# A change to a kernel

A Trainium2 kernel in Tile for eight cores. Each change is traced through the code before it is run; then its result is given, and at the end why.

## The inputs

From the reference program:

~~~python
D_MODEL = 1024
BATCH = 1
SEQ = 2048
DEPTH = 2
GRID_W = 64
CTX_LEN = 256
BRANCH_W = D_MODEL // 4
D_MIX = 4 * BRANCH_W
MLA_V_DIM = 64
MLA_HEADS = BRANCH_W // MLA_V_DIM
MLA_NOPE_DIM = 64
MLA_ROPE_DIM = 32
MLA_QK_DIM = MLA_NOPE_DIM + MLA_ROPE_DIM
MLA_Q_RANK = 192
MLA_KV_RANK = 128
GQA_HEAD_DIM = 64
GQA_HEADS = BRANCH_W // GQA_HEAD_DIM
GQA_KV_HEADS = GQA_HEADS // 2
CHUNK = 128
CM_GROUPS = 4
CM_GDIM = BRANCH_W // CM_GROUPS
FNET_GROUPS = 4
Q_BLOCK = 128
ROPE_THETA = 10000.0
EPS = 1e-6
IN_SPLITS = (
    MLA_Q_RANK, MLA_KV_RANK, MLA_ROPE_DIM, BRANCH_W,
    GQA_HEADS * GQA_HEAD_DIM, GQA_KV_HEADS * GQA_HEAD_DIM, GQA_KV_HEADS * GQA_HEAD_DIM, BRANCH_W,
    BRANCH_W, BRANCH_W, BRANCH_W,
    BRANCH_W, BRANCH_W,
)
IN_WIDTH = sum(IN_SPLITS)
SPLIT_IDX = tuple(sum(IN_SPLITS[: i + 1]) for i in range(len(IN_SPLITS) - 1))
kernel_name = "hybrid_parallel_groups_mla_gqa_gmlp_fnet_dit"
_drawn_inputs = setup_float32
def setup_float32(seed: int = 0) -> dict:
    key = jax.random.key(0)
    ks = jax.random.split(key, 24)
    f32 = jnp.float32
    def nrm(k, shape, scale):
        return jax.random.normal(k, shape, f32) * scale
    def gain(k, shape):
        return 1.0 + 0.02 * jax.random.normal(k, shape, f32)
    L, D = DEPTH, D_MODEL
    return {
        "x": nrm(ks[0], (BATCH, SEQ, D), 1.0),
        "c": nrm(ks[1], (BATCH, D), 1.0),
        "ctx": nrm(ks[2], (BATCH, CTX_LEN, D), 1.0),
        "c_ctx": nrm(ks[3], (D,), 1.0),
        "norm_g": gain(ks[4], (L, D)),
        "w_mod": nrm(ks[5], (L, D, 3 * D), 0.5 * D ** -0.5),
        "b_mod": nrm(ks[6], (L, 3 * D), 0.02),
        "w_in": nrm(ks[7], (L, D, IN_WIDTH), D ** -0.5),
        "mla_q_norm": gain(ks[8], (L, MLA_Q_RANK)),
        "mla_w_uq": nrm(ks[9], (L, MLA_Q_RANK, MLA_HEADS * MLA_QK_DIM), MLA_Q_RANK ** -0.5),
        "mla_kv_norm": gain(ks[10], (L, MLA_KV_RANK)),
        "mla_w_ukv": nrm(ks[11], (L, MLA_KV_RANK, MLA_HEADS * (MLA_NOPE_DIM + MLA_V_DIM)), MLA_KV_RANK ** -0.5),
        "mla_qn": gain(ks[12], (L, MLA_QK_DIM)),
        "mla_kn": gain(ks[13], (L, MLA_QK_DIM)),
        "gqa_qn": gain(ks[14], (L, GQA_HEAD_DIM)),
        "gqa_kn": gain(ks[15], (L, GQA_HEAD_DIM)),
        "cm_ln_g": gain(ks[16], (L, BRANCH_W)),
        "cm_ln_b": nrm(ks[17], (L, BRANCH_W), 0.02),
        "cm_w_s": nrm(ks[18], (L, CM_GROUPS, CHUNK, CHUNK), CHUNK ** -0.5),
        "cm_b_s": gain(ks[19], (L, CM_GROUPS, CHUNK)),
        "fnet_w": nrm(ks[20], (L, BRANCH_W, BRANCH_W), BRANCH_W ** -0.5),
        "w_out": nrm(ks[21], (L, D_MIX, D), D_MIX ** -0.5),
    }
def setup_float32(seed=0):
    import zlib
    import numpy as np
    out = dict(_drawn_inputs(seed))
    spreads = {}
    factors = {'ctx': 8.0,
     'c_ctx': 8.0,
     'norm_g': 7.781,
     'b_mod': 2.866,
     'mla_q_norm': 21.376,
     'mla_w_uq': 5.269,
     'mla_kv_norm': 24.051,
     'mla_qn': 8.0,
     'mla_kn': 8.0,
     'gqa_qn': 8.0,
     'gqa_kn': 8.0,
     'cm_ln_g': 8.0,
     'cm_ln_b': 8.0,
     'cm_b_s': 8.0}
    for name, (base, spread) in spreads.items():
        noise = np.random.default_rng([zlib.crc32(name.encode()), seed]).standard_normal(out[name].shape)
        drawn = base * np.exp(spread * noise) if base else spread * noise
        out[name] = __import__('jax').numpy.asarray(drawn.astype(out[name].dtype))
    for name, factor in factors.items():
        out[name] = (out[name] * factor).astype(out[name].dtype)
    return out
def setup_inputs():
    return {k: jnp.asarray(v).astype(jnp.bfloat16) for k, v in setup_float32(0).items()}
~~~

## The kernel

This version passes the check below. Parts that the changes do not touch are left out, as marked.

~~~python
import contextlib
import numpy as np
import ml_dtypes
import concourse.bass as bass
from concourse import mybir
BF = mybir.dt.bfloat16
F32 = mybir.dt.float32
HF = mybir.dt.float16
ALU = mybir.AluOpType
ACTF = mybir.ActivationFunctionType
AX = mybir.AxisListType
EPS = 1e-6
AXES = ("core_a", "core_b", "hbm")
GRP = [list(range(8))]
NT = 288
VW = 646
# ... lines 17 to 32 left out
def _consts():
    off, parts = {}, []
    pos = 0
    def add(name, a):
# ... lines 37 to 77 left out
    cc = np.kron(np.eye(2), np.cos(ang)) * (0.5 / 8)
# ... lines 79 to 82 left out
def _rope_tabs():
    def tab(d, pos):
# ... lines 85 to 105 left out
def _dft_tabs():
# ... lines 107 to 111 left out
    for r in range(8):
# ... lines 113 to 118 left out
        outc[r, :, :, 0] = np.cos(a).transpose(1, 0, 2) / 16
        outc[r, :, :, 1] = np.sin(a).transpose(1, 0, 2) / 16
    return _bf(out.reshape(8, 128, 8192)), _bf(outc.reshape(8, 128, 128))
def kernel(tc, ins, outs):
    nc = tc.nc
    ins = {k: v[tuple(slice(None) for _ in v.shape)] for k, v in ins.items()}
    cb_np, off, ncb = _consts()
    tm_np, tg_np = _rope_tabs()
    df_np, dfc_np = _dft_tabs()
    cb_d = nc.inline_tensor(cb_np, name="cb")
    tm_d = nc.inline_tensor(tm_np, name="tabm")
# ... lines 130 to 136 stand in the diff
    lnsc_d = nc.inline_tensor(ln_np, name="lnsc")
    def D(t):
        return t[:] if not isinstance(t, bass.AP) else t
    with (
        tc.sbuf_pool(name="cst", bufs=1) as cst,
        tc.psum_pool(name="ps", bufs=1) as ps,
        contextlib.ExitStack() as es,
    ):
        st_es = contextlib.ExitStack()
        st = st_es.enter_context(tc.sbuf_pool(name="st", bufs=1))
        pid = nc.sync.partition_id()
        dma = nc.sync.dma_start
        def A(name="a"):
# ... lines 150 to 166 stand in the diff
        dma(out=vr[38:40, 0:96], in_=ins["mla_qn"][:, :])
        dma(out=vr[40:42, 0:96], in_=ins["mla_kn"][:, :])
# ... lines 169 to 189 stand in the diff
                if nm == "w0":
                    u = cst.tile([128, 2, 384], BF, name=f"wuq_{l}", tag="wuq")
                    dma(out=u[:, 0, :], in_=ins["mla_w_uq"][l, 0:128, :])
                    dma(out=u[0:64, 1, :], in_=ins["mla_w_uq"][l, 128:192, :])
                    W["uq"] = u
# ... lines 195 to 240 stand in the diff
        qm = cst.tile([128, 4, NT], HF, name="qm")
# ... lines 242 to 295 stand in the diff
            for kk in range(2):
                k = 2 * k2 + kk
                for h in range(2):
                    nc.tensor.transpose(out=tpx[:, kk, h * 128 : h * 128 + 128], in_=xin[:, h, k * 128 : k * 128 + 128], identity=ident)
                nc.tensor.transpose(out=tpx[:, kk, 256:288], in_=cin[:, k * 128 : k * 128 + 128], identity=C("ident", 32, 32))
            if k2 % 2:
# ... lines 302 to 329 stand in the diff
            def gcol(i, n=128, lo=0):
                return vc_[lo:n, i : i + 1]
            sm = 96.0 ** -0.5
            sg = 64.0 ** -0.5
# ... lines 334 to 347 stand in the diff
                sq = wk.tile([128, 4, NT], BF, name="sq", tag="sq", bufs=2)
                nc.scalar.activation(sq[:], xT[:, s_, :], ACTF.Square)
                for k in range(4 * q4, 4 * q4 + 4):
                    nc.tensor.matmul(ssx[:, 0:NT], lhsT=ones, rhs=sq[:, k % 4, :], start=k == 0, stop=k == 7)
            rx = wk.tile([128, NT], F32, name="rx", tag="rx", bufs=1)
            nc.scalar.activation(rx[:], ssx[:, 0:NT], ACTF.Ln, bias=EPS, scale=1.0 / 1024)
            nc.scalar.activation(rx[:], rx[:], ACTF.Exp, scale=-0.5)
            hx = wk.tile([128, 8, NT], HF, name="hx", tag="hx", bufs=1)
            for k in range(8):
                tx = wk.tile([128, NT], F32, name="tx", tag="tx", bufs=2)
                nc.vector.tensor_mul(tx[:], xT[:, k, :], rx[:])
                Ax, sx = Amod[:, l, 0, k : k + 1], modc[:, l, k, 0:1]
# ... lines 360 to 368 stand in the diff
            TOK = [(0, 128), (128, 128), (256, 32)]
            pkv = A()
            proj(pkv[:, 0:NT], W["w0"], 192, 128)
            sqkv = wk.tile([128, NT], BF, name="sqkv", tag="sqs")
            nc.scalar.activation(sqkv[:], pkv[:, 0:NT], ACTF.Square)
            pk2 = MM()
            proj(pk2[:, 0:NT], W["w1"], 256, 128)
            pcr = MM()
            proj(pcr[0:64, 512 : 512 + NT], W["w0"], 128, 64)
            proj(pcr[64:96, 512 : 512 + NT], W["w0"], 320, 32)
# ... lines 379 to 390 left out
            nc.vector.tensor_copy(cqs[:, 0, 0:NQ], pcr[:, 0:NQ])
            nc.vector.tensor_copy(cqs[0:64, 1, 0:NQ], pcr[0:64, 512 : 512 + NQ])
            nc.scalar.activation(sqcq[:, 0, 0:NQ], cqs[:, 0, 0:NQ], ACTF.Square)
            nc.scalar.activation(sqcq[0:64, 1, 0:NQ], cqs[0:64, 1, 0:NQ], ACTF.Square)
            def head_norm(groups, rh, n):
                sst = ps.tile([128, 512], F32, name="psv", tag="pv", bufs=1)
                nmm = sum(g["m"] for g in groups)
                i = 0
# ... lines 399 to 435 stand in the diff
                    for j in range(2):
                        h = h0 + j
                        nc.tensor.matmul(p[0:64, j * 512 : j * 512 + NT], lhsT=W["ukv"][:, h * 128 : h * 128 + 64], rhs=ckvn[:], start=True, stop=True)
                        nc.tensor.matmul(p[64:96, j * 512 : j * 512 + NT], lhsT=cb[64:96, off["ident"] + 64 : off["ident"] + 96], rhs=kr[64:96, :], start=True, stop=True)
                    return p[0:96, :].rearrange("p (m t) -> p m t", m=2)[:, :, 0:NT]
# ... lines 441 to 456 stand in the diff
            )
            v1w = W["ukv"][:].rearrange("p (h c) -> p h c", h=4)[:, :, 64:128]
            for ti, (t0, tn) in enumerate(TOK):
                p = A()
                nf = 256
                for k in range(8):
                    nc.tensor.matmul(p[0:tn, 256:384], lhsT=hx[:, k, t0 : t0 + tn], rhs=W["w1"][:, k, 384:512], start=k == 0, stop=k == 7)
                nc.tensor.matmul(p[0:tn, 0:256], lhsT=ckvn[:, t0 : t0 + tn], rhs=v1w, start=True, stop=True)
                dst = xv[:, ti, 0:390] if ti < 2 else xc[:, 0:390]
                nc.vector.tensor_copy(dst.rearrange("p (h c) -> p h c", c=65)[:, :, 0:64], p[0:tn, 0:384].rearrange("p (h c) -> p h c", c=64))
                if ti < 2 or not last:
                    pf = A()
                    for k in range(8):
                        nc.tensor.matmul(pf[0:tn, 0:256], lhsT=hx[:, k, t0 : t0 + tn], rhs=W["w2"][:, k, :], start=k == 0, stop=k == 7)
                    dst = xv[:, ti, 390:646] if ti < 2 else xc[:, 390:646]
# ... lines 472 to 475 left out
            for ti, (t0, tn) in enumerate(TOK):
                if ti == 2 and last:
                    continue
                p = A()
                for k in range(8):
                    nc.tensor.matmul(p[0:tn, 0:256], lhsT=hx[:, k, t0 : t0 + tn], rhs=W["w4"][:, k, 512:768], start=k == 0, stop=k == 7)
                st = wk.tile([128, 6], F32, name="st", tag="st")
                nc.vector.bn_stats(st[0:tn, :], p[0:tn, 0:256])
                nc.vector.bn_aggr(mv[0:tn, ti, :], st[0:tn, :])
                nc.scalar.activation(rs[0:tn, ti : ti + 1], mv[0:tn, ti, 1:2], ACTF.Ln, bias=EPS)
                nc.scalar.activation(rs[0:tn, ti : ti + 1], rs[0:tn, ti : ti + 1], ACTF.Exp, scale=-0.5)
# ... lines 487 to 503 stand in the diff
            for i in range(4):
                nc.gpsimd.dma_start(out=vcx[32 * i : 32 * i + 32, :, :], in_=Call[:].rearrange("p (n i) c -> p n i c", i=4)[:, :, i, :])
            sscq = A()
            nc.tensor.matmul(sscq[:, 0:NQ], lhsT=ones, rhs=sqcq[:, 0, 0:NQ], start=True, stop=False)
            nc.tensor.matmul(sscq[:, 0:NQ], lhsT=C("ones", 128, 64), rhs=sqcq[0:64, 1, 0:NQ], start=False, stop=True)
            rcq = wk.tile([128, NT], F32, name="rcq", tag="rkv", bufs=1)
            nc.scalar.activation(rcq[:, 0:NQ], sscq[:, 0:NQ], ACTF.Ln, bias=EPS, scale=1.0 / 192)
            nc.scalar.activation(rcq[:, 0:NQ], rcq[:, 0:NQ], ACTF.Exp, scale=-0.5)
            cqn = wk.tile([128, 2, NT], HF, name="cqn", tag="cqn", bufs=1)
            nc.vector.scalar_tensor_tensor(out=cqn[:, 0, 0:NQ], in0=cqs[:, 0, 0:NQ], scalar=gcol(34 + l), in1=rcq[:, 0:NQ], op0=ALU.mult, op1=ALU.mult)
# ... lines 514 to 517 left out
            def mk_q1(h0):
                def f():
                    p = MM()
                    for j in range(2):
                        h = h0 + j
                        nc.tensor.matmul(p[0:96, j * 512 : j * 512 + NQ], lhsT=W["uq"][:, 0, h * 96 : h * 96 + 96], rhs=cqn[:, 0, 0:NQ], start=True, stop=False)
                        nc.tensor.matmul(p[0:96, j * 512 : j * 512 + NQ], lhsT=W["uq"][0:64, 1, h * 96 : h * 96 + 96], rhs=cqn[0:64, 1, 0:NQ], start=False, stop=True)
                    return p[0:96, :].rearrange("p (m t) -> p m t", m=2)[:, :, 0:NQ]
                return f
            def mk_q2():
                p = MM()
                for j in range(2):
                    proj(p[:, j * 512 : j * 512 + NQ], W["w1"], 128 * j, 128, NQ)
# ... lines 531 to 547 stand in the diff
            )
            G = wk.tile([128, 8, NT], BF, name="G", tag="G", bufs=1)
            uT = wk.tile([128, 2, NT], BF, name="uT", tag="uT", bufs=1)
            for gi, (wn, c0) in enumerate((("w3", 0), ("w4", 0), ("w4", 768), ("w5", 0))):
                for j in range(2):
                    p = A()
                    proj(p[:, 0:NQ], W[wn], c0 + 128 * j, 128, NQ)
                    th = wk.tile([128, NT], BF, name="th", tag="us")
                    nc.scalar.activation(th[:, 0:NQ], p[:, 0:NQ], ACTF.Tanh, scale=0.5)
                    nc.vector.scalar_tensor_tensor(out=G[:, 2 * gi + j, 0:NQ], in0=th[:, 0:NQ], scalar=1.0, in1=p[:, 0:NQ], op0=ALU.add, op1=ALU.mult)
            for j in range(2):
                p = A()
# ... lines 560 to 565 stand in the diff
                    for gg in range(2):
                        g = 2 * j + gg
                        o = p[64 * gg : 64 * gg + 64, half * 128 : half * 128 + 128]
                        nc.tensor.matmul(o, lhsT=vn[:, half, g * 64 : g * 64 + 64], rhs=wsT[:, l * 4 + g, :], start=True, stop=False)
# ... lines 570 to 576 stand in the diff
                nc.tensor.matmul(p[:, 0:256], lhsT=C("cc", 128), rhs=W["fw"][:, i, :], start=True, stop=True)
                nc.tensor.matmul(p[:, 256:512], lhsT=C("sc", 128), rhs=W["fw"][:, i, :], start=True, stop=True)
                nc.vector.tensor_copy(M12[:, i, :, :], p[:].rearrange("p (a c) -> p a c", a=2))
            def vx(kt):
                R, half = kt // 2, kt % 2
                return Vall[:, R, half * VW : half * VW + VW]
            def kvh(h):
                return h if h < 4 else 4 + (h - 4) // 2
            def k_pass2(h, kt):
                if kt < 16:
                    R, half = kt // 2, kt % 2
# ... lines 588 to 599 left out
            att = wk.tile([128, 2, 512], BF, name="att", tag="att", bufs=1)
            def p1(h, c):
# ... lines 602 to 610 left out
                else:
# ... lines 612 to 615 left out
                    P = 96 if h < 4 else 64
                    nc.vector.tensor_reduce(nmz[:, 2 * (h // 4) + h % 2, :, P], mx[:], axis=AX.X, op=ALU.max, negate=True)
            def row(h):
                q, P = qa(h)
# ... lines 620 to 623 left out
            def p2(h, c):
                q, _ = qa(h)
                m = 4 if c < 4 else 2
                pt = wk.tile([128, 4, 256], BF, name="pt", tag="pt", bufs=4)
# ... lines 628 to 632 left out
            def pv(h, c):
                pt = pts.pop((h, c))
# ... lines 635 to 681 left out
            if not last:
                for hb in range(2):
                    p = A()
                    for i in range(4):
                        h = 4 * hb + i
                        q, P = qa(h)
                        nc.tensor.matmul(p[32 * i : 32 * i + 32, 0:256], lhsT=q[:, 256:288], rhs=Kc[:, kvh(h), :], start=True, stop=True)
                    nm = wk.tile([128, 1], HF, name="nmc", tag="nm")
                    nc.vector.tensor_reduce(nm[:], p[:, 0:256], axis=AX.X, op=ALU.max, negate=True)
                    rowp = A()
                    P = 96 if hb == 0 else 64
                    nc.tensor.matmul(rowp[P : P + 1, 0:128], lhsT=nm[:], rhs=ident, start=True, stop=True)
                    dst = (qm if hb == 0 else qg)[P : P + 1, :, 256:288]
                    nc.vector.tensor_copy(dst, rowp[P : P + 1, 0:128].rearrange("p (h t) -> p h t", h=4))
                p = A()
                for h in range(8):
                    q, P = qa(h)
# ... lines 699 to 715 left out
                for i in range(4):
                    nc.tensor.transpose(out=tpc[:, i, :], in_=attc[:, i * 128 : i * 128 + 128], identity=C("ident", 32, 32))
                nc.vector.tensor_mul(yT[:, 0:4, 256:288], tpc[:], G[:, 0:4, 256:288])
                for j in range(2):
                    p = A()
                    for gg in range(2):
                        g = 2 * j + gg
                        o = p[64 * gg : 64 * gg + 64, 0:32]
                        for n in range(2):
                            nc.tensor.matmul(o, lhsT=vcx[:, n, VW + g * 64 : VW + 64 + g * 64], rhs=wsTn[:, n, g, :], start=n == 0, stop=False)
# ... lines 726 to 732 stand in the diff
                    for kt in range(2):
                        nc.tensor.matmul(p[:, 0:64], lhsT=vcx[:, kt, 390 + ct * 128 : 518 + ct * 128], rhs=dfc[:, kt, :], start=kt == 0, stop=kt == 1)
                    nc.vector.tensor_copy(ABc[:, ct, :], p[:, 0:64])
                for j in range(2):
                    p = A()
# ... lines 738 to 745 left out
            if last:
                xo = wk.tile([128, 8, 256], BF, name="xo", tag="hx", bufs=1)
            for d in range(8):
                p = A()
                for k in range(8):
                    nc.tensor.matmul(p[:, 0:NQ], lhsT=wo[:, k, d * 128 : d * 128 + 128], rhs=yT[:, k, 0:NQ], start=k == 0, stop=k == 7)
                gtx = modc[:, l, 16 + d, 0:1]
                dst = xo[:, d, :] if last else xT[:, d, 0:256]
                nc.vector.scalar_tensor_tensor(out=dst, in0=p[:, 0:256], scalar=gtx, in1=xT[:, d, 0:256], op0=ALU.mult, op1=ALU.add)
                if not last:
# ... lines 756 to 762 stand in the diff
            tpo = ps.tile([128, 8, 128], BF, name="pso", tag="a", bufs=3)
            for d in range(8):
                nc.tensor.transpose(out=tpo[:, d, :], in_=xo[:, d, h * 128 : h * 128 + 128], identity=ident)
            nc.vector.tensor_copy(xtm[:, h, :], tpo[:].rearrange("p a b -> p (a b)"))
        ov = outs[0][0].rearrange("(r h p) d -> p r h d", r=8, h=2)
        oall = [cst.tile([128, 8, 1024], BF, name="oall0", tag="Kall"), cst.tile([128, 8, 1024], BF, name="oall1", tag="Vall")]
        with tc.collective(replica_groups=GRP, shared_outs=[o[:] for o in oall], sems=2) as cc:
            for h in range(2):
                inc = cc.remote_dma_broadcast_einops(oall[h][:], xtm[:, h, :], remote_sem=cc.sems[h], repeat="R p f -> S p R f")
                cc.wait_inc(cc.sems[h], inc, acquire=[oall[h][:]])
# ... lines 773 to 775 left out
~~~

## The check

Each version is built for the chip and then run in the instruction-level simulator with its race detector on. The run must end, and the outputs must be finite and agree with the reference within bounds. A version can fail by a data race, a semaphore race, a deadlock, NaN or inf, wrong values, a read of memory that it has not written, or a refusal by the build. The simulator fills memory that was never written with NaN and refuses most reads of bytes that still belong to an earlier tile. Tile gives a tile its slot at its first write; tiles of one tag take their slots in the order in which the code first writes them, while other ready work may be reordered; a deadlock over slots is found when the kernel is built.

## Change 1, to the kernel above

~~~diff
--- before.py
+++ after.py
@@ -130,7 +130,10 @@
     tg_d = nc.inline_tensor(tg_np, name="tabg")
     df_d = nc.inline_tensor(df_np, name="dftx")
     dfc_d = nc.inline_tensor(dfc_np, name="dftc")
-    idf_d = nc.inline_tensor(np.eye(4, dtype=np.float32), name="idf")
+    idf_d = nc.inline_tensor(np.eye(48, dtype=np.float32), name="idf")
+    ki_np = np.zeros((32, 8, 6, NT), np.float16)
+    ki_np[0, :, 0:4] = 1
+    ki_d = nc.inline_tensor(ki_np.reshape(32, 8 * 6 * NT), name="kinit")
     ln_np = np.zeros((8, 1), np.float32)
     ln_np[:4] = 1 / 96.0
     ln_np[4:] = 1 / 64.0
@@ -150,17 +153,27 @@
             return ps.tile([128, 512], F32, name="psa", tag="a", bufs=3)
         def MM():
             return ps.tile([128, 1024], F32, name="psm", tag="mm", bufs=2)
-        vr = st.tile([64, 128], BF, name="vr")
-        nc.vector.memset(vr[:], 0.0)
-        dma(out=vr[0:8, :], in_=ins["c"].rearrange("o (k p) -> (o k) p", p=128))
-        dma(out=vr[8:16, :], in_=ins["c_ctx"].rearrange("(k p) -> k p", p=128))
+        def after(ins_, prev, sync=True):
+            cl = mybir.DependencyClass.Sync if sync else mybir.DependencyClass.NoSync
+            tc.add_manual_dep(ins_.ins, prev.ins.name, mybir.DependencyInfo(cl, mybir.DependencyReason.DATA), reason="order")
+        vc0 = st.tile([16, 128], BF, name="vc0")
+        dma(out=vc0[0:8, :], in_=ins["c"].rearrange("o (k p) -> (o k) p", p=128))
+        dma(out=vc0[8:16, :], in_=ins["c_ctx"].rearrange("(k p) -> k p", p=128))
         cb = cst.tile([128, ncb], BF, name="cbs")
         dma(out=cb[:], in_=cb_d[:])
+        wm = cst.tile([128, 2, 8, 384], BF, name="wm", tag="Vall")
+        dma(out=wm[:, 0], in_=ins["w_mod"][0].rearrange("(k p) c -> p k c", p=128))
+        bm = st.tile([2, 2, 384], BF, name="bm")
+        dma(out=bm[:], in_=ins["b_mod"].partition_broadcast(2))
         xin = st.tile([128, 2, 1024], BF, name="xin")
         dma(out=xin[:], in_=ins["x"][0].rearrange("(h p) d -> p h d", p=128))
         cin = st.tile([32, 1024], BF, name="cin")
         dma(out=cin[:], in_=ins["ctx"][0])
+        vr = st.tile([64, 128], BF, name="vr")
+        nc.vector.memset(vr[:], 0.0)
         dma(out=vr[16:32, :], in_=ins["norm_g"].rearrange("l (k p) -> (l k) p", p=128))
+        idf = cst.tile([48, 48], F32, name="idfs")
+        dma(out=idf[:], in_=idf_d[:])
         dma(out=vr[32:34, :], in_=ins["mla_kv_norm"][:, :])
         dma(out=vr[34:36, :], in_=ins["mla_q_norm"][:, 0:128])
         dma(out=vr[36:38, 0:64], in_=ins["mla_q_norm"][:, 128:192])
@@ -169,21 +182,12 @@
         for o in (0, 64):
             dma(out=vr[42:44, o : o + 64], in_=ins["gqa_qn"][:, :])
             dma(out=vr[44:46, o : o + 64], in_=ins["gqa_kn"][:, :])
-        idf = st.tile([4, 4], F32, name="idfs")
-        dma(out=idf[:], in_=idf_d[:])
-        bm = st.tile([2, 2, 384], BF, name="bm")
-        dma(out=bm[:], in_=ins["b_mod"].partition_broadcast(2))
-        wm = []
-        for l in range(2):
-            w = st.tile([128, 8, 384], BF, name=f"wm{l}")
-            dma(out=w[:], in_=ins["w_mod"][l].rearrange("(k p) c -> p k c", p=128))
-            wm.append(w)
         lnsc = cst.tile([8, 1], F32, name="lnscs")
         dma(out=lnsc[:], in_=lnsc_d[:])
         WG = {"w0": (0, 352), "w1": (608, 512), "w2": (2144, 256), "w3": (352, 256), "w4": (1120, 1024), "w5": (2400, 256)}
-        def load_w(l):
-            W = {}
-            for nm, (c0, n) in WG.items():
+        def load_w(l, names, W):
+            for nm in names:
+                c0, n = WG[nm]
                 w = cst.tile([128, 8, n], BF, name=f"{nm}_{l}", tag=nm)
                 dma(out=w[:], in_=ins["w_in"][l, :, c0 : c0 + n].rearrange("(k p) c -> p k c", p=128))
                 W[nm] = w
@@ -195,46 +199,26 @@
                     u = cst.tile([128, 512], BF, name=f"wukv_{l}", tag="wukv")
                     dma(out=u[:], in_=ins["mla_w_ukv"][l])
                     W["ukv"] = u
+        def load_fw(l, W):
             fw = cst.tile([128, 2, 256], BF, name=f"fw_{l}", tag="fw")
             dma(out=fw[:], in_=ins["fnet_w"][l].rearrange("(k p) c -> p k c", p=128))
             W["fw"] = fw
-            return W
         def load_wo(l):
             wo = cst.tile([128, 8, 1024], BF, name=f"wo_{l}", tag="w4")
             dma(out=wo[:], in_=ins["w_out"][l].rearrange("(k p) c -> p k c", p=128))
             return wo
-        W0 = load_w(0)
-        tabm = cst.tile([96, 2, NT], F32, name="tabms")
-        dma(out=tabm[:], in_=tm_d[bass.ds(pid, 1), :, :].rearrange("o p (a t) -> (o p) a t", a=2))
-        tabg = cst.tile([128, 2, NT], F32, name="tabgs")
-        dma(out=tabg[:], in_=tg_d[bass.ds(pid, 1), :, :].rearrange("o p (a t) -> (o p) a t", a=2))
-        cws = st.tile([128, 8, 128], BF, name="cws")
-        dma(out=cws[:], in_=ins["cm_w_s"].rearrange("l g p q -> p (l g) q"))
-        p0 = (pid % 4) * 32
-        cwc = st.tile([32, 4, 128], BF, name="cwc")
-        dma(out=cwc[:], in_=ins["cm_w_s"][0, :, bass.ds(p0, 32), :].rearrange("g p q -> p g q"))
-        cbs = cst.tile([1, 8, 128], BF, name="cbsr")
-        dma(out=cbs[:], in_=ins["cm_b_s"].rearrange("l g p -> (l g p)").unsqueeze(0).rearrange("o (a p) -> o a p", p=128))
-        cbc = cst.tile([1, 4, 32], BF, name="cbcr")
-        dma(out=cbc[:], in_=ins["cm_b_s"][0:1, :, bass.ds(p0, 32)])
-        lng = cst.tile([128, 2, 256], BF, name="lng")
-        dma(out=lng[:], in_=ins["cm_ln_g"].partition_broadcast(128))
-        lnb = cst.tile([128, 2, 256], BF, name="lnb")
-        dma(out=lnb[:], in_=ins["cm_ln_b"].partition_broadcast(128))
         def load_dfx(i):
             t = cst.tile([128, 4, 512], BF, name="dfxs", tag="dfx", bufs=2)
             dma(out=t[:], in_=df_d[bass.ds(pid, 1), :, i * 2048 : i * 2048 + 2048].rearrange("o p (a t) -> (o p) a t", a=4))
             return t
-        dfc = cst.tile([128, 2, 64], BF, name="dfcs")
-        dma(out=dfc[:], in_=dfc_d[bass.ds(pid, 1), :, :].rearrange("o p (a t) -> (o p) a t", a=2))
         def C(nm, n, p=128, p_lo=0):
             return cb[p_lo:p, off[nm] : off[nm] + n]
         ident = C("ident", 128)
         ones = C("ones", 128)
         nc.scalar.preload_act_table_set("natural_log_exp_and_others")
         Kall = cst.tile([128, 8, 6, NT], HF, name="Kall", tag="Kall")
-        Vall = cst.tile([128, 8, 2 * VW], BF, name="Vall", tag="Vall")
         Call = nc.dram_tensor("Call", [32, 8, VW + 256], BF, kind="Internal")
+        Modd = [nc.dram_tensor(f"Modd{l}", [2, 8, 384], F32, kind="Internal") for l in range(2)]
         xk = cst.tile([96, 6, NT], HF, name="xk")
         xv = cst.tile([128, 2, VW], BF, name="xv")
         xc = cst.tile([32, VW + 256], BF, name="xc")
@@ -242,54 +226,75 @@
         qg = cst.tile([128, 4, NT], HF, name="qg")
         nmz = cst.tile([128, 4, 2, 128], HF, name="nmz")
         rhl = [cst.tile([64, NT], BF, name=f"rhl{i}") for i in range(2)]
-        modall = st.tile([2, 8, 2, 384], F32, name="modall")
         nc.gpsimd.memset(rhl[0][:], 0.0)
         nc.gpsimd.memset(rhl[1][:], 0.0)
         nc.gpsimd.memset(xk[64:96, 4:6, :], 0.0)
         nc.gpsimd.memset(xk[64:65, 4:6, :], 1.0)
-        nc.vector.memset(Kall[96:128, :, :, :], 0.0)
-        nc.vector.memset(Kall[96:97, :, 0:4, :], 1.0)
-        nc.vector.memset(xv[:], 2.0)
-        nc.vector.memset(xc[:], 2.0)
-        nc.vector.memset(qm[96:128, :, :], 0.0)
-        nc.vector.memset(qg[64:128, :, :], 0.0)
-        nc.vector.memset(nmz[:], 0.0)
+        nc.gpsimd.memset(xv[:, :, 0:390].rearrange("p a (h c) -> p a h c", c=65)[:, :, :, 64:65], 2.0)
+        nc.gpsimd.memset(xc[:, 0:390].rearrange("p (h c) -> p h c", c=65)[:, :, 64:65], 2.0)
+        nc.gpsimd.memset(qm[96:128, :, :], 0.0)
+        nc.gpsimd.memset(qg[64:128, :, :], 0.0)
+        nc.gpsimd.memset(nmz[:], 0.0)
         cps = ps.tile([128, 1024], BF, name="psb", tag="a", bufs=3)
-        nc.tensor.transpose(out=cps[:, 0:64], in_=vr[:, :], identity=C("ident", 64, 64))
-        vc_ = cst.tile([128, 64], F32, name="vcols")
-        nc.vector.tensor_copy(vc_[:], cps[:, 0:64])
+        nc.tensor.transpose(out=cps[:, 0:16], in_=vc0[:, :], identity=C("ident", 16, 16))
+        vcc = st.tile([128, 16], F32, name="vcc")
+        nc.vector.tensor_copy(vcc[:], cps[:, 0:16])
         ce = st.tile([128, 16], F32, name="ce")
-        nc.scalar.activation(ce[:], vc_[:, 0:16], ACTF.Exp, scale=-1.0)
+        nc.scalar.activation(ce[:], vcc[:], ACTF.Exp, scale=-1.0)
         nc.vector.tensor_scalar_add(ce[:], ce[:], 1.0)
         nc.vector.reciprocal(ce[:], ce[:])
         cs = st.tile([128, 2, 8], HF, name="cs")
-        nc.vector.tensor_mul(cs[:].rearrange("p a k -> p (a k)"), ce[:], vc_[:, 0:16])
-        mods = st.tile([2, 2, 384], F32, name="mods")
-        for l in range(2):
+        nc.vector.tensor_mul(cs[:].rearrange("p a k -> p (a k)"), ce[:], vcc[:])
+        mods = cst.tile([2, 2, 384], F32, name="mods")
+        modc = cst.tile([128, 2, 24, 2], F32, name="modc")
+        Amod = cst.tile([128, 2, 2, 8], F32, name="Amod")
+        vc_ = cst.tile([128, 64], F32, name="vcols")
+        def mod_vec(l):
             mp = A()
             for k in range(8):
-                nc.tensor.matmul(mp[0:2, 0:384], lhsT=cs[:, :, k], rhs=wm[l][:, k, :], start=k == 0, stop=k == 7)
-            nc.vector.tensor_add(mods[:, l, :], mp[0:2, 0:384], bm[:, l, :])
-        with tc.collective(replica_groups=GRP, shared_outs=[modall[:]], sems=1) as cc:
-            (recv,) = cc.sems
-            inc = cc.remote_dma_broadcast_einops(
-                modall[:].rearrange("p r l c -> p r (l c)"), mods[:].rearrange("p l c -> p (l c)"), remote_sem=recv, repeat="R p f -> S p R f"
-            )
-            cc.wait_inc(recv, inc, acquire=[modall[:]])
-        modc = cst.tile([128, 2, 24, 2], F32, name="modc")
-        tp = A()
-        for l in range(2):
-            for R in range(8):
-                for j in range(3):
-                    o = ((l * 8 + R) * 3 + j) * 2
-                    nc.tensor.transpose(out=tp[:, o : o + 2], in_=modall[:, R, l, j * 128 : j * 128 + 128], identity=idf[0:2, 0:2])
-        nc.vector.tensor_copy(modc[:].rearrange("p a b c -> p (a b c)"), tp[:, 0:96])
-        Amod = cst.tile([128, 2, 2, 8], F32, name="Amod")
-        for l in range(2):
+                nc.tensor.matmul(mp[0:2, 0:384], lhsT=cs[:, :, k], rhs=wm[:, l, k, :], start=k == 0, stop=k == 7)
+            return nc.vector.tensor_add(mods[:, l, :], mp[0:2, 0:384], bm[:, l, :])
+        def mod_send(l):
+            with tc.collective(replica_groups=GRP, shared_outs=[Modd[l][:]], sems=1) as cc:
+                (recv,) = cc.sems
+                inc = cc.remote_dma_broadcast_einops(Modd[l][:], mods[:, l, :], remote_sem=recv, repeat="R p f -> S p R f")
+                cc.wait_inc(recv, inc, acquire=[Modd[l][:]])
+        def mod_cols(l, pool):
+            mrow = pool.tile([48, 128], F32, name=f"mrow{l}", tag="mrow")
+            nc.scalar.dma_start(out=mrow[:], in_=Modd[l][:].rearrange("c r (j p) -> (c r j) p", p=128))
+            tp = A()
+            nc.tensor.transpose(out=tp[:, 0:48], in_=mrow[:], identity=idf[:])
+            nc.vector.tensor_copy(modc[:, l].rearrange("p j c -> p c j"), tp[:, 0:48].rearrange("p (c j) -> p c j", c=2))
             for cnd in range(2):
                 nc.vector.scalar_tensor_tensor(
                     out=Amod[:, l, cnd, :], in0=modc[:, l, 8:16, cnd], scalar=1.0, in1=vc_[:, 16 + 8 * l : 24 + 8 * l], op0=ALU.add, op1=ALU.mult
                 )
+        m0 = mod_vec(0)
+        mod_send(0)
+        W0, mix = {}, {}
+        load_w(0, ["w0"], W0)
+        hold = dma(out=wm[:, 1], in_=ins["w_mod"][1].rearrange("(k p) c -> p k c", p=128))
+        after(hold, m0)
+        load_w(0, ["w1"], W0)
+        tabg = cst.tile([128, 2, NT], F32, name="tabgs")
+        dma(out=tabg[:], in_=tg_d[bass.ds(pid, 1), :, :].rearrange("o p (a t) -> (o p) a t", a=2))
+        tabm = cst.tile([96, 2, NT], F32, name="tabms")
+        dma(out=tabm[:], in_=tm_d[bass.ds(pid, 1), :, :].rearrange("o p (a t) -> (o p) a t", a=2))
+        load_w(0, ["w2", "w4"], W0)
+        lng = cst.tile([128, 2, 256], BF, name="lng")
+        dma(out=lng[:], in_=ins["cm_ln_g"].partition_broadcast(128))
+        lnb = cst.tile([128, 2, 256], BF, name="lnb")
+        dma(out=lnb[:], in_=ins["cm_ln_b"].partition_broadcast(128))
+        dma(out=Kall[96:128].rearrange("p r h t -> p (r h t)"), in_=ki_d[:])
+        p0 = (pid % 4) * 32
+        cbs = cst.tile([1, 8, 128], BF, name="cbsr")
+        dma(out=cbs[:], in_=ins["cm_b_s"].rearrange("l g p -> (l g p)").unsqueeze(0).rearrange("o (a p) -> o a p", p=128))
+        cbc = cst.tile([1, 4, 32], BF, name="cbcr")
+        dma(out=cbc[:], in_=ins["cm_b_s"][0:1, :, bass.ds(p0, 32)])
+        load_w(0, ["w3", "w5"], W0)
+        load_fw(0, W0)
+        dfc = cst.tile([128, 2, 64], BF, name="dfcs")
+        dma(out=dfc[:], in_=dfc_d[bass.ds(pid, 1), :, :].rearrange("o p (a t) -> (o p) a t", a=2))
         xT = cst.tile([128, 8, NT], F32, name="xT")
         for k2 in range(4):
             tpx = ps.tile([128, 2, 512], BF, name="psb2", tag="a", bufs=3)
@@ -302,28 +307,40 @@
                 nc.scalar.copy(xT[:, 2 * k2 : 2 * k2 + 2, :], tpx[:, :, 0:NT])
             else:
                 nc.vector.tensor_copy(xT[:, 2 * k2 : 2 * k2 + 2, :], tpx[:, :, 0:NT])
-        wsT = cst.tile([128, 8, 128], BF, name="wsT")
-        for g2 in range(2):
-            tpw = ps.tile([128, 4, 128], BF, name="psb3", tag="a", bufs=3)
-            for g in range(4):
-                nc.tensor.transpose(out=tpw[:, g, :], in_=cws[:, g2 * 4 + g, :], identity=ident)
-            nc.vector.tensor_copy(wsT[:, g2 * 4 : g2 * 4 + 4, :], tpw[:])
-        wsTc = st.tile([128, 4, 32], BF, name="wsTc")
-        tpw = ps.tile([128, 4, 32], BF, name="psb4", tag="a", bufs=3)
-        for g in range(4):
-            nc.tensor.transpose(out=tpw[:, g, :], in_=cwc[:, g, :], identity=C("ident", 32, 32))
-        nc.vector.tensor_copy(wsTc[:], tpw[:])
-        hot_np = np.zeros((8, 128, 2), np.float32)
-        for r in range(8):
-            hot_np[r, :, r // 4] = 1
-        hot_d = nc.inline_tensor(hot_np, name="hot")
-        hot = st.tile([128, 2], F32, name="hots")
-        dma(out=hot[:], in_=hot_d[bass.ds(pid, 1), :, :].rearrange("o p a -> (o p) a"))
-        wsTn = cst.tile([128, 2, 4, 32], BF, name="wsTn")
-        for n in range(2):
-            nc.vector.tensor_scalar(wsTn[:, n, :, :], wsTc[:], hot[:, n : n + 1], None, op0=ALU.mult)
+        cps = ps.tile([128, 1024], BF, name="psb", tag="a", bufs=3)
+        nc.tensor.transpose(out=cps[:, 0:64], in_=vr[:, :], identity=C("ident", 64, 64))
+        nc.vector.tensor_copy(vc_[:], cps[:, 0:64])
+        mod_cols(0, st)
+        mod_vec(1)
+        Vall = cst.tile([128, 8, 2 * VW], BF, name="Vall", tag="Vall")
         st_es.close()
         wk = es.enter_context(tc.sbuf_pool(name="wk", bufs=2, reuse_waits="tile"))
+        cws = wk.tile([128, 8, 128], BF, name="cws", tag="t10", bufs=1)
+        dma(out=cws[:], in_=ins["cm_w_s"].rearrange("l g p q -> p (l g) q"))
+        cwc = wk.tile([32, 4, 128], BF, name="cwc", tag="att", bufs=1)
+        dma(out=cwc[:], in_=ins["cm_w_s"][0, :, bass.ds(p0, 32), :].rearrange("g p q -> p g q"))
+        def token_mix():
+            wsT = cst.tile([128, 8, 128], BF, name="wsT")
+            for g2 in range(2):
+                tpw = ps.tile([128, 4, 128], BF, name="psb3", tag="a", bufs=3)
+                for g in range(4):
+                    nc.tensor.transpose(out=tpw[:, g, :], in_=cws[:, g2 * 4 + g, :], identity=ident)
+                nc.vector.tensor_copy(wsT[:, g2 * 4 : g2 * 4 + 4, :], tpw[:])
+            wsTc = wk.tile([128, 4, 32], BF, name="wsTc", bufs=1)
+            tpw = ps.tile([128, 4, 32], BF, name="psb4", tag="a", bufs=3)
+            for g in range(4):
+                nc.tensor.transpose(out=tpw[:, g, :], in_=cwc[:, g, :], identity=C("ident", 32, 32))
+            nc.vector.tensor_copy(wsTc[:], tpw[:])
+            hot_np = np.zeros((8, 128, 2), np.float32)
+            for r in range(8):
+                hot_np[r, :, r // 4] = 1
+            hot_d = nc.inline_tensor(hot_np, name="hot")
+            hot = wk.tile([128, 2], F32, name="hots", bufs=1)
+            dma(out=hot[:], in_=hot_d[bass.ds(pid, 1), :, :].rearrange("o p a -> (o p) a"))
+            wsTn = cst.tile([128, 2, 4, 32], BF, name="wsTn")
+            for n in range(2):
+                nc.vector.tensor_scalar(wsTn[:, n, :, :], wsTc[:], hot[:, n : n + 1], None, op0=ALU.mult)
+            return wsT, wsTn
         def layer(l, W):
             last = l == 1
             NQ = 256 if last else NT
@@ -334,14 +351,6 @@
             gq = cst.tile([128, 2], F32, name=f"gq{l}", tag="gq")
             nc.vector.tensor_scalar_mul(gq[:, 0:1], gcol(38 + l), sm)
             nc.vector.tensor_scalar_mul(gq[:, 1:2], gcol(42 + l), sg)
-            rq1 = cst.tile([96, 96], HF, name=f"rq1{l}", tag="rq1")
-            rk1 = cst.tile([96, 96], HF, name=f"rk1{l}", tag="rk1")
-            rq2 = cst.tile([128, 128], HF, name=f"rq2{l}", tag="rq2")
-            rk2 = cst.tile([128, 128], HF, name=f"rk2{l}", tag="rk2")
-            nc.vector.tensor_scalar(rk1[:], C("rtm", 96, 96), gcol(40 + l, 96), None, op0=ALU.mult)
-            nc.vector.tensor_scalar(rk2[:], C("rtg", 128), gcol(44 + l), None, op0=ALU.mult)
-            nc.vector.tensor_scalar(rq1[:], C("rtm", 96, 96), gq[0:96, 0:1], None, op0=ALU.mult)
-            nc.vector.tensor_scalar(rq2[:], C("rtg", 128), gq[:, 1:2], None, op0=ALU.mult)
             ssx = A()
             for q4 in range(2):
                 s_ = slice(4 * q4, 4 * q4 + 4)
@@ -360,9 +369,10 @@
                 Ac, sc_ = Amod[:, l, 1, k : k + 1], modc[:, l, k, 1:2]
                 if k % 2:
                     nc.scalar.activation(hx[:, k, 0:256], tx[:, 0:256], ACTF.Identity, bias=sx, scale=Ax)
+                    nc.scalar.activation(hx[:, k, 256:288], tx[:, 256:288], ACTF.Identity, bias=sc_, scale=Ac)
                 else:
                     nc.vector.tensor_scalar(hx[:, k, 0:256], tx[:, 0:256], Ax, sx, op0=ALU.mult, op1=ALU.add)
-                nc.gpsimd.tensor_scalar(hx[:, k, 256:288], tx[:, 256:288], Ac, sc_, op0=ALU.mult, op1=ALU.add)
+                    nc.vector.tensor_scalar(hx[:, k, 256:288], tx[:, 256:288], Ac, sc_, op0=ALU.mult, op1=ALU.add)
             def proj(dst, w, c0, M, n=NT):
                 for k in range(8):
                     nc.tensor.matmul(dst, lhsT=w[:, k, c0 : c0 + M], rhs=hx[:, k, 0:n], start=k == 0, stop=k == 7)
@@ -399,37 +409,37 @@
                 for gi, g in enumerate(groups):
                     P, m = g["P"], g["m"]
                     s = g["make"]()
-                    t1 = wk.tile([P, m, NT], F32, name="t1", tag=f"t1{gi}", bufs=1)
-                    qb = wk.tile([P, m, NT], HF, name="qb", tag=f"qb{gi}", bufs=1)
+                    tab = wk.tile([P, 2, m, NT], HF, name="tab", tag="pt", bufs=4)
+                    ta, tb = tab[:, 0], tab[:, 1]
                     sq_ = wk.tile([P, m, NT], BF, name="sqh", tag="sq", bufs=2)
-                    nc.scalar.copy(qb[:, :, 0:n], s)
                     nc.scalar.activation(sq_[:, :, 0:n], s, ACTF.Square)
-                    nc.vector.scalar_tensor_tensor(out=t1[:, :, 0:n], in0=s, scalar=g["cos"], in1=g["tab"][:, 0, 0:n].unsqueeze(1).broadcast_to([P, m, n]), op0=ALU.mult, op1=ALU.mult)
+                    nc.vector.scalar_tensor_tensor(out=ta[:, :, 0:n], in0=s, scalar=g["cos"], in1=g["tab"][:, 0, 0:n].unsqueeze(1).broadcast_to([P, m, n]), op0=ALU.mult, op1=ALU.mult)
+                    nc.vector.scalar_tensor_tensor(out=tb[:, :, 0:n], in0=s, scalar=g["cos"], in1=g["tab"][:, 1, 0:n].unsqueeze(1).broadcast_to([P, m, n]), op0=ALU.mult, op1=ALU.mult)
                     for j in range(m):
                         kk = g["kind"] + j
                         sel = C("sel96", 32, 96)[:, kk * 8 : kk * 8 + 8] if P == 96 else C("sel128", 16)[:, kk * 8 : kk * 8 + 8]
                         nc.tensor.matmul(sst[0:8, 0:n], lhsT=sel, rhs=sq_[:, j, 0:n], start=i == 0, stop=i == nmm - 1)
                         i += 1
-                    g["t1"], g["qb"] = t1, qb
+                    g["ta"], g["tb"] = ta, tb
                 rf = wk.tile([8, NT], F32, name="rf", tag="rf", bufs=1)
                 nc.scalar.activation(rf[:, 0:n], sst[0:8, 0:n], ACTF.Ln, bias=EPS, scale=lnsc[:, 0:1])
                 nc.scalar.activation(rf[:, 0:n], rf[:, 0:n], ACTF.Exp, scale=-0.5)
                 nc.vector.tensor_copy(rh[0:8, 0:n], rf[:, 0:n])
                 nc.vector.tensor_sub(rh[32:40, 0:n], rf[:, 0:n], rh[0:8, 0:n])
                 for gi, g in enumerate(groups):
-                    P, m, t1, qb = g["P"], g["m"], g["t1"], g["qb"]
-                    rot = MM()[0:P, :].rearrange("p (m t) -> p m t", m=2)
-                    for j in range(m):
-                        nc.tensor.matmul(rot[:, j, 0:n], lhsT=g["rt"], rhs=qb[:, j, 0:n], start=True, stop=True)
-                    t2 = wk.tile([P, m, NT], F32, name="t2", tag="t2", bufs=1)
-                    nc.vector.tensor_mul(t2[:, :, 0:n], rot[:, 0:m, 0:n], g["tab"][:, 1, 0:n].unsqueeze(1).broadcast_to([P, m, n]))
-                    nc.gpsimd.tensor_add(t1[:, :, 0:n], t1[:, :, 0:n], t2[:, :, 0:n])
+                    P, m, ta, tb = g["P"], g["m"], g["ta"], g["tb"]
                     rr = MM()[0:P, :].rearrange("p (m t) -> p m t", m=2)
                     for j in range(m):
                         kk = g["kind"] + j
                         bs = C("bsel96", 384, 64)[:, kk * 96 : kk * 96 + 96] if P == 96 else C("bsel128", 256, 64)[:, kk * 128 : kk * 128 + 128]
                         nc.tensor.matmul(rr[:, j, 0:n], lhsT=bs, rhs=rh[:, 0:n], start=True, stop=True)
-                    g["out"](t1, rr)
+                    rs_ = wk.tile([P, m, NT], F32, name="rs_", tag="rs_", bufs=2)
+                    nc.scalar.copy(rs_[:, :, 0:n], rr[:, 0:m, 0:n])
+                    rot = MM()[0:P, :].rearrange("p (m t) -> p m t", m=2)
+                    for j in range(m):
+                        nc.tensor.matmul(rot[:, j, 0:n], lhsT=C("ident", P, P), rhs=ta[:, j, 0:n], start=True, stop=False)
+                        nc.tensor.matmul(rot[:, j, 0:n], lhsT=g["rt"], rhs=tb[:, j, 0:n], start=False, stop=True)
+                    g["out"](rot[:, 0:m, 0:n], rs_[:, :, 0:n])
             def mk_k1(h0):
                 def f():
                     p = MM()
@@ -441,16 +451,16 @@
                 return f
             def out_k1(h0):
                 def f(t1, rr):
-                    nc.vector.tensor_mul(xk[:, h0 : h0 + 2, :], t1[:], rr[:, :, 0:NT])
+                    nc.vector.tensor_mul(xk[:, h0 : h0 + 2, :], t1, rr)
                 return f
             def out_k2(t1, rr):
-                nc.vector.tensor_mul(xk[0:64, 4, :], t1[0:64, 0, :], rr[0:64, 0, 0:NT])
-                nc.vector.tensor_mul(xk[0:64, 5, :], t1[64:128, 0, :], rr[64:128, 0, 0:NT])
+                nc.vector.tensor_mul(xk[0:64, 4, :], t1[0:64, 0, :], rr[0:64, 0, :])
+                nc.vector.tensor_mul(xk[0:64, 5, :], t1[64:128, 0, :], rr[64:128, 0, :])
             head_norm(
                 [
-                    dict(make=lambda: pk2[:].rearrange("p (m t) -> p m t", m=2)[:, 0:1, 0:NT], P=128, m=1, kind=0, rt=rk2[:], cos=gcol(44 + l), tab=tabg, out=out_k2),
-                    dict(make=mk_k1(0), P=96, m=2, kind=0, rt=rk1[:], cos=gcol(40 + l, 96), tab=tabm, out=out_k1(0)),
-                    dict(make=mk_k1(2), P=96, m=2, kind=2, rt=rk1[:], cos=gcol(40 + l, 96), tab=tabm, out=out_k1(2)),
+                    dict(make=lambda: pk2[:].rearrange("p (m t) -> p m t", m=2)[:, 0:1, 0:NT], P=128, m=1, kind=0, rt=C("rtg", 128), cos=gcol(44 + l), tab=tabg, out=out_k2),
+                    dict(make=mk_k1(0), P=96, m=2, kind=0, rt=C("rtm", 96, 96), cos=gcol(40 + l, 96), tab=tabm, out=out_k1(0)),
+                    dict(make=mk_k1(2), P=96, m=2, kind=2, rt=C("rtm", 96, 96), cos=gcol(40 + l, 96), tab=tabm, out=out_k1(2)),
                 ],
                 rhl[0],
                 NT,
@@ -487,17 +497,19 @@
                 z = wk.tile([128, 256], BF, name="z", tag="z")
                 nc.vector.tensor_scalar(z[0:tn, :], p[0:tn, 0:256], mv[0:tn, ti, 0:1], rs[0:tn, ti : ti + 1], op0=ALU.subtract, op1=ALU.mult)
                 dst = vn[:, ti, :] if ti < 2 else xc[:, VW : VW + 256]
-                nc.gpsimd.tensor_mul(z[0:tn, :], z[0:tn, :], lng[0:tn, l, :])
-                nc.gpsimd.tensor_add(dst, z[0:tn, :], lnb[0:tn, l, :])
+                nc.vector.tensor_mul(z[0:tn, :], z[0:tn, :], lng[0:tn, l, :])
+                nc.vector.tensor_add(dst, z[0:tn, :], lnb[0:tn, l, :])
             sh_outs = [Kall[0:96].rearrange("p r h t -> p r (h t)"), Vall[:], Call[:]]
             with tc.collective(replica_groups=GRP, shared_outs=[Kall[:], Vall[:], Call[:]], sems=3) as cc:
-                for src, dst, sem, acq in (
-                    (xk[:].rearrange("p h t -> p (h t)"), sh_outs[0], cc.sems[0], Kall[:]),
-                    (xv[:].rearrange("p h t -> p (h t)"), sh_outs[1], cc.sems[1], Vall[:]),
-                    (xc[:], sh_outs[2], cc.sems[2], Call[:]),
+                incs = []
+                for src, dst, sem in (
+                    (xk[:].rearrange("p h t -> p (h t)"), sh_outs[0], cc.sems[0]),
+                    (xv[:].rearrange("p h t -> p (h t)"), sh_outs[1], cc.sems[1]),
+                    (xc[:], sh_outs[2], cc.sems[2]),
                 ):
-                    inc = cc.remote_dma_broadcast_einops(dst, src, remote_sem=sem, repeat="R p f -> S p R f")
-                    cc.wait_inc(sem, inc, acquire=[acq])
+                    incs.append(cc.remote_dma_broadcast_einops(dst, src, remote_sem=sem, repeat="R p f -> S p R f"))
+                for sem, inc, acq in zip(cc.sems, incs, (Kall, Vall, Call)):
+                    cc.wait_inc(sem, inc, acquire=[acq[:]])
             Kc = wk.tile([128, 6, 256], HF, name="Kc", tag="Kc", bufs=1)
             nc.gpsimd.tensor_copy(Kc[:].rearrange("p h (r t) -> p h r t", r=8), Kall[:, :, :, 256:288].rearrange("p r h t -> p h r t"))
             vcx = wk.tile([128, 2, VW + 256], BF, name="vcx", tag="vcx", bufs=1)
@@ -531,17 +543,17 @@
                 return p[:].rearrange("p (m t) -> p m t", m=2)[:, :, 0:NQ]
             def out_q1(h0):
                 def f(t1, rr):
-                    nc.vector.tensor_mul(qm[0:96, h0 : h0 + 2, 0:NQ], t1[:, :, 0:NQ], rr[:, :, 0:NQ])
+                    nc.vector.tensor_mul(qm[0:96, h0 : h0 + 2, 0:NQ], t1, rr)
                 return f
             def out_q2(t1, rr):
                 qv = qg[0:64].rearrange("p (a b) t -> p a b t", b=2)
-                nc.vector.tensor_mul(qv[:, :, 0, 0:NQ], t1[0:64, :, 0:NQ], rr[0:64, :, 0:NQ])
-                nc.vector.tensor_mul(qv[:, :, 1, 0:NQ], t1[64:128, :, 0:NQ], rr[64:128, :, 0:NQ])
+                nc.vector.tensor_mul(qv[:, :, 0, 0:NQ], t1[0:64], rr[0:64])
+                nc.vector.tensor_mul(qv[:, :, 1, 0:NQ], t1[64:128], rr[64:128])
             head_norm(
                 [
-                    dict(make=mk_q1(0), P=96, m=2, kind=0, rt=rq1[:], cos=gq[0:96, 0:1], tab=tabm, out=out_q1(0)),
-                    dict(make=mk_q1(2), P=96, m=2, kind=2, rt=rq1[:], cos=gq[0:96, 0:1], tab=tabm, out=out_q1(2)),
-                    dict(make=mk_q2, P=128, m=2, kind=0, rt=rq2[:], cos=gq[:, 1:2], tab=tabg, out=out_q2),
+                    dict(make=mk_q1(0), P=96, m=2, kind=0, rt=C("rtm", 96, 96), cos=gq[0:96, 0:1], tab=tabm, out=out_q1(0)),
+                    dict(make=mk_q1(2), P=96, m=2, kind=2, rt=C("rtm", 96, 96), cos=gq[0:96, 0:1], tab=tabm, out=out_q1(2)),
+                    dict(make=mk_q2, P=128, m=2, kind=0, rt=C("rtg", 128), cos=gq[:, 1:2], tab=tabg, out=out_q2),
                 ],
                 rhl[1],
                 NQ,
@@ -560,6 +572,9 @@
                 proj(p[:, 0:NQ], W["w4"], 256 + 128 * j, 128, NQ)
                 nc.scalar.copy(uT[:, j, 0:NQ], p[:, 0:NQ])
             yT = wk.tile([128, 8, NT], BF, name="yT", tag="yT", bufs=1)
+            if not last:
+                mix["w"] = token_mix()
+            wsT, wsTn = mix["w"]
             for j in range(2):
                 p = A()
                 for half in range(2):
@@ -570,7 +585,7 @@
                         nc.tensor.matmul(o, lhsT=C("ones", 64, 1), rhs=cbs[:, l * 4 + g, :], start=False, stop=True)
                 us = wk.tile([128, NT], BF, name="us", tag="us")
                 nc.vector.scalar_tensor_tensor(out=us[:, 0:256], in0=p[:, 0:256], scalar=0.5, in1=uT[:, j, 0:256], op0=ALU.mult, op1=ALU.mult)
-                nc.gpsimd.tensor_mul(yT[:, 4 + j, 0:256], us[:, 0:256], G[:, 4 + j, 0:256])
+                nc.vector.tensor_mul(yT[:, 4 + j, 0:256], us[:, 0:256], G[:, 4 + j, 0:256])
             M12 = wk.tile([128, 2, 2, 256], BF, name="M12", tag="t11", bufs=1)
             for i in range(2):
                 p = A()
@@ -726,7 +741,7 @@
                         nc.tensor.matmul(o, lhsT=C("ones", 64, 1), rhs=cbc[:, g, :], start=False, stop=True)
                     us = wk.tile([128, NT], BF, name="us", tag="us")
                     nc.vector.scalar_tensor_tensor(out=us[:, 0:32], in0=p[:, 0:32], scalar=0.5, in1=uT[:, j, 256:288], op0=ALU.mult, op1=ALU.mult)
-                    nc.gpsimd.tensor_mul(yT[:, 4 + j, 256:288], us[:, 0:32], G[:, 4 + j, 256:288])
+                    nc.vector.tensor_mul(yT[:, 4 + j, 256:288], us[:, 0:32], G[:, 4 + j, 256:288])
                 ABc = wk.tile([128, 2, 64], BF, name="ABc", tag="ABc", bufs=1)
                 for ct in range(2):
                     p = A()
@@ -756,7 +771,11 @@
                     nc.vector.scalar_tensor_tensor(out=xT[:, d, 256:288], in0=p[:, 256:288], scalar=modc[:, l, 16 + d, 1:2], in1=xT[:, d, 256:288], op0=ALU.mult, op1=ALU.add)
             return xo
         layer(0, W0)
-        W1 = load_w(1)
+        mod_send(1)
+        mod_cols(1, wk)
+        W1 = {}
+        load_w(1, list(WG), W1)
+        load_fw(1, W1)
         xo = layer(1, W1)
         xtm = wk.tile([128, 2, 1024], BF, name="xtm", tag="G", bufs=1)
         for h in range(2):
~~~

### Trace

1. Hunks in order.
 - Constants: `idf_d` becomes 48x48, and `ki_d` [32, 13824] fp16 is added.
 - Prologue: `after`, `vc0`, and `wm` in `cst` tag "Vall"; `bm`, `vr` and `idf` move.
 - Weights: `load_w(l, names, W)` and `load_fw`.
 - DRAM `Modd0/1` replaces `modall`. Memsets move to gpsimd, and those of `xv`/`xc` shrink.
 - Modulation is split into `mod_vec`, `mod_send`, `mod_cols`.
 - `cws`/`cwc` move to `wk` (tags "t10", "att"), read by `token_mix()`.
 - `rq1/rk1/rq2/rk2` go, and `hx` context columns leave gpsimd.
 - `head_norm` uses `tab` (tag "pt") and `rs_`; `rot` accumulates in PSUM.
 - The collective sends three times, then waits three times. Several gpsimd ops become vector.
 - Layer 1 modulation is sent after layer 0.

2. Conditioning. `vc0` rows 0-7 are c and 8-15 c_ctx, both by DMA. The transpose [16,128] to `cps[:, 0:16]` uses `C("ident", 16, 16)`, and `vcc`, `ce`, `cs` follow. `vr` rows 0-15 stay zero by memset. Does any later read want them? `vc_` is read through `gcol(32+l)` and upward and through columns 16..31. Those rows are loaded, and the second `cps` fills `vc_` before `mod_cols(0, st)`.

3. `wm` is 2*8*384*2 = 12288 B in the slot of `Vall` (8*1292*2 = 20672 B). Half 0 is loaded early and half 1 by `hold`. `mod_vec(0)` reads `wm[:, 0]`; `mod_vec(1)`, traced after `hold`, reads `wm[:, 1]`. `after(hold, m0)` makes the SP queue wait for the add in `mod_vec(0)`. Could m0 need a DMA queued behind `hold`? Its inputs are `cb`, `vc0`, `wm[:, 0]` and `bm`, all issued above it. No cycle.

4. `Vall` shares the one slot of tag "Vall" with `wm`, which is written earlier, so its first write (the layer 0 collective) needs `wm` released. The last reader of `wm` is the eighth matmul of `mod_vec(1)`, which does not depend on the layer. A peer must not write before that release: `shared_outs=[Kall[:], Vall[:], Call[:]]` names the tile. The `oall` tiles likewise take used slots of these two tags with a collective as first writer.

5. `mod_send(l)`: source `mods[:, l, :]` is [2,384]; destination `Modd[l]` [2,8,384] under "R p f -> S p R f" gives p=2, R=8, f=384, as `Call` has [32,8,902] from `xc`. `mods` lives in `cst`, so closing `st` does not take away row 1 before `mod_send(1)`. The add for l=1 writes bytes disjoint from the l=0 send.

6. `mod_cols`: row of `mrow` = c*24 + r*3 + j, 48 rows of 128, contiguous in DRAM. The fp32 transpose against `idf[:]` 48x48 gives `tp[:, 0:48]`, and column c*24+(3r+j) goes to `modc[p, l, 3r+j, c]`. The old index was ((l*8+R)*3+j)*2+c, the same place. First row c=0,r=0,j=0 goes to (0,0); middle row 24 to (0,1); last row 47 to (23,1). The load follows `wait_inc(..., acquire=[Modd[l][:]])`, which is the order needed between the peer writes and the ACT queue's read. That load depends on m0, so the earlier Exp on ACT cannot wait behind it in a cycle.

7. Narrower memsets. `xv` columns 65h+64 for h=0..5 get 2.0; columns 65h..65h+63 come from the V copy `[:, :, 0:64]`; 390..645 come from the "w2" projection. For `xc`, columns 646..901 come from the `VW` copy in layer 0. In layer 1 the context copies past 390 are skipped, but those bytes keep layer 0 values, so nothing unwritten is broadcast. `xk[64:96, 4:6]` is unchanged.

8. `Kall[96:128]`: 32 rows by 8*6*288 = 13824 fp16. Partition 96, heads 0..3 is 1, the rest 0, equal to the removed memsets. Kall's later writes touch `Kall[0:96]`, and the collective names all of `Kall`, so the DMA is ordered before it.

9. `head_norm` algebra. Old: gain*cos*s + sin[i]*sum_j rt[j,i]*gain[j]*s[j]. New: ident with ta = s*gain*cos, plus `rt` with tb = s*gain*sin taken at j. They are equal if sin is the same for the two members of a rotated pair and the sign sits in rt. The lines of `_rope_tabs` and of "rtm" are left out, so the sign's place cannot be read; ordinary rope tables satisfy this. The gain is still applied once: `rt` is now the plain `C("rtm", ...)`.

10. Dtypes. `ta`/`tb` are fp16 beside a bf16 stationary operand; `proj` already pairs bf16 `W` with fp16 `hx`. Magnitudes: gains near 8 on projections of order 100 give low thousands, under 65504. The rounding added is about 2^-11 on values stored as fp16 afterwards.

11. PSUM. `rot[:, j, 0:n]` begins at column 512*j, so each j owns a bank; ident has start=True and `rt` start=False, stop=True. Do two groups share a bank? One group per bank and the pair runs in sequence, so the start flag's bit clear over the bank, as the Trainium skill describes PSUM, hurts nothing. The final multiply takes `rot` from PSUM and `rs_` from SBUF: one PSUM input, within the VectorE limit of the PSUM page. Old code had one too.

12. Slots. "pt" has 4 slots, now max(2304, 2048) B. Group passes write three `tab` tiles, released by the matmuls into the three `rot` tiles; the q pass takes the fourth slot, then freed ones. "rs_" has two slots and each is dropped after its output multiply. "mm": `rr` then `rot`, `rr` released by the scalar copy. With `pk2` and `pcr` before them, the chain drains in code order.

13. `cws` holds "t10" and `cwc` "att" until `token_mix`, which runs in layer 0 after `yT` is made. `att` is made after it, so no circle there. Does another "t10" tile come first? The printed t1 users are gone and `M12` uses "t11"; lines 379-390 and 514-517 are left out and are not guessed at. `p0`, `ident` and `dma` exist at the calls; `mix["w"]` serves layer 1, and `wsT`/`wsTn` are in `cst`.

14. Space. `wk` loses t12, t2, three qb, and part of t10 and of t11; it gains `rs_` (4608), 1024 in "pt", `wsTc`, `hot`, `mrow`. `st` loses 24 KiB of `wm`, while `cst` gains about 3 KiB. `wk` and `st` each shrink.

15. Collective order: three sends with separate semaphores, then three waits, each matching its own `inc` in `zip` order. No semaphore is shared.

16. `hx` context columns: ACT for odd k, DVE for even, with the same `Ac`, `sc_`. `z`, `us` products move to DVE on matching start partitions.

17. Weighing: no fault follows from the printed lines. The riskiest access is the broadcast into `Vall` over `wm`'s bytes, closed by `shared_outs=[Kall[:], Vall[:], Call[:]]` with `mod_vec(1)` traced earlier. What remains open is the pairing of the sine table and unseen "t10" users. The forecast is that the version should pass.

Verdict before the run: it passes the check (chance of passing: 82 in 100).

### Result

The version passed the check.

## Why change 1 passed

A near version deadlocked:

~~~text
concourse.bass_interp.DeadlockException: Deadlock detected!
Tile gq1_2028 (needed by I-2029, InstTensorScalarPtr from kernel.py::352) is waiting for a slot of tag 'gq' of pool 'cst' (bufs=1); all of that tag's slots are held by gq0_279.
Tile wo_0_1908 (needed by I-1909, InstDMACopy from kernel.py::208) is waiting for a slot of tag 'w4' of pool 'cst' (bufs=1); all of that tag's slots are held by w4_0_198.
Tile w0_1_2009 (needed by I-2010, InstDMACopy from kernel.py::192) is waiting for a slot of tag 'w0' of pool 'cst' (bufs=1); all of that tag's slots are held by w0_0_182.
[cut]
~~~

From that version to this one:

~~~diff
--- before.py
+++ after.py
@@ -173,5 +173,5 @@
         nc.vector.memset(vr[:], 0.0)
         dma(out=vr[16:32, :], in_=ins["norm_g"].rearrange("l (k p) -> (l k) p", p=128))
-        idf = st.tile([48, 48], F32, name="idfs")
+        idf = cst.tile([48, 48], F32, name="idfs")
         dma(out=idf[:], in_=idf_d[:])
         dma(out=vr[32:34, :], in_=ins["mla_kv_norm"][:, :])
~~~

The easiest break was the lifetime of `idf`. `mod_cols(1, wk)` transposes with `identity=idf[:]` after `layer(0, W0)`, long after `st_es.close()`. The line that keeps this right is `idf = cst.tile([48, 48], F32, name="idfs")`: the `cst` pool stays open, so no `wk` tile takes those bytes.

The near version differs only in `st.tile` there. `wk` is opened straight after `st` closes, with `reuse_waits="tile"`, so a layer 0 tile placed on those bytes must wait for the last reader of `idf`. That reader writes `tp = A()`, a tag "a" tile. Tiles of one tag are first written in code order, so it comes behind layer 0's own "a" tiles. Layer 0 waits for the transpose and the transpose waits for layer 0.

The message fits: `gq0_279`, `w4_0_198` and `w0_0_182` are still held, so layer 0 never finished, and `wo_0_1908`, which is layer 0's own, and layer 1's `gq1_2028` and `w0_1_2009` wait for those slots. Those are victims. The printed lines name neither `idf` nor the `wk` tile that lay on its bytes; that the pool of `idf` is at fault is shown by the diff, whose one line removes the deadlock. The rule comes from the slot order stated in the check and from the code. The build found the deadlock, so nothing reached a chip.

The trace in hindsight. The forecast was right, but the risk that the near version exposes was not closed. Step 5 asked the right question of `mods` ("closing `st` does not take away row 1") and never asked it of `idf`; step 6 used "`idf[:]` 48x48" without its pool. Step 17 named `Vall` over `wm` as riskiest.

Step 14 is false: "`st` loses 24 KiB of `wm`". Two tiles of 8*384*2 = 6144 B make 12288 B, 12 KiB; the 24 KiB is `modall`, 8*2*384*4 = 24576 B. That `wk` and `st` each shrink still holds.

Step 9 left the sign and pairing of the sine table open, and step 13 the unseen "t10" users; the pass settles both for the simulator. Step 10's magnitudes were a guess.

To carry over. When work is moved past the close of a pool whose space a later pool reuses, check every operand that it still reads, constants such as an identity included: each must live in a pool that stays open, or the later pool's tiles may wait on a reader queued behind them.
